# A change to a kernel

A Trainium2 kernel in raw Bass. Each change is traced through the code before it is run; then its result is given, and at the end why.

## The inputs

From the reference program:

~~~python
D_MODEL = 1024
BATCH = 1
SEQ = 2048
DEPTH = 1
N_MIXERS = 2
N_POOL_LAYERS = (DEPTH + N_MIXERS - 1) // N_MIXERS
N_LRU_LAYERS = DEPTH // N_MIXERS
N_META = 16
POOL_WINDOWS = (2, 4, 8, 16)
N_POOL_GROUPS = len(POOL_WINDOWS)
POOL_GROUP = D_MODEL // N_POOL_GROUPS
LRU_WIDTH = D_MODEL
LRU_HEADS = 4
LRU_HEAD_DIM = LRU_WIDTH // LRU_HEADS
LRU_C = 8.0
CONV_WIDTH = 4
CONV_LEFT = 1
N_DIRS = 2
N_EXPERTS = 16
CAPACITY_FACTOR = 2
D_EXPERT = 2048
RMS_EPS = 1e-6
kernel_name = "hybrid_pool_rglru_ec_moe_encoder"
_drawn_inputs = setup_inputs
def setup_inputs(seed: int = 0) -> dict:
    key = jax.random.key(seed)
    ks = jax.random.split(key, 20)
    f32 = jnp.float32
    nrm = lambda k, s: jax.random.normal(k, s, f32)
    R, H, hd = LRU_WIDTH, LRU_HEADS, LRU_HEAD_DIM
    a8 = jax.random.uniform(ks[12], (N_LRU_LAYERS, N_DIRS, R), f32, 0.9, 0.999)
    s = a8 ** (1.0 / LRU_C)
    lam = jnp.log(s) - jnp.log1p(-s)
    return {
        "x": nrm(ks[0], (BATCH, SEQ, D_MODEL)),
        "meta_tokens": nrm(ks[1], (N_META, D_MODEL)),
        "norm_mix": 1.0 + 0.02 * nrm(ks[2], (DEPTH, D_MODEL)),
        "norm_ffn": 1.0 + 0.02 * nrm(ks[3], (DEPTH, D_MODEL)),
        "norm_final": 1.0 + 0.02 * nrm(ks[4], (D_MODEL,)),
        "pool_w": nrm(ks[5], (N_POOL_LAYERS, N_POOL_GROUPS, POOL_GROUP, POOL_GROUP)) * POOL_GROUP ** -0.5,
        "pool_scale": 1.0 + 0.02 * nrm(ks[6], (N_POOL_LAYERS, D_MODEL)),
        "lru_w_in": nrm(ks[7], (N_LRU_LAYERS, D_MODEL, 2 * R)) * D_MODEL ** -0.5,
        "lru_conv_w": nrm(ks[8], (N_LRU_LAYERS, CONV_WIDTH, R)) * CONV_WIDTH ** -0.5,
        "lru_conv_b": 0.01 * nrm(ks[9], (N_LRU_LAYERS, R)),
        "lru_w_gates": nrm(ks[10], (N_LRU_LAYERS, N_DIRS, 2, H, hd, hd)) * hd ** -0.5,
        "lru_b_gates": 0.01 * nrm(ks[11], (N_LRU_LAYERS, N_DIRS, 2, H, hd)),
        "lru_lambda": lam,
        "lru_w_out": nrm(ks[13], (N_LRU_LAYERS, R, D_MODEL)) * R ** -0.5,
        "router_w": nrm(ks[14], (DEPTH, D_MODEL, N_EXPERTS)) * D_MODEL ** -0.5,
        "moe_w_gate": nrm(ks[15], (DEPTH, N_EXPERTS, D_MODEL, D_EXPERT)) * D_MODEL ** -0.5,
        "moe_w_up": nrm(ks[16], (DEPTH, N_EXPERTS, D_MODEL, D_EXPERT)) * D_MODEL ** -0.5,
        "moe_w_down": nrm(ks[17], (DEPTH, N_EXPERTS, D_EXPERT, D_MODEL)) * D_EXPERT ** -0.5,
    }
def setup_inputs(seed=0):
    import zlib
    import numpy as np
    out = dict(_drawn_inputs(seed))
    spreads = {}
    factors = {'meta_tokens': 6.924,
     'norm_mix': 3.501,
     'norm_ffn': 4.969,
     'norm_final': 2.862,
     'pool_scale': 3.45}
    for name, (base, spread) in spreads.items():
        noise = np.random.default_rng([zlib.crc32(name.encode()), seed]).standard_normal(out[name].shape)
        drawn = base * np.exp(spread * noise) if base else spread * noise
        out[name] = __import__('jax').numpy.asarray(drawn.astype(out[name].dtype))
    for name, factor in factors.items():
        out[name] = (out[name] * factor).astype(out[name].dtype)
    return out
~~~

## The kernel

This version passes the check below. Parts that the changes do not touch are left out, as marked.

~~~python
from contextlib import ExitStack
import numpy as np
import concourse.bass as bass
from concourse import mybir
D = 1024
SEQ = 2048
META = 16
T = SEQ + META
NE = 16
CAP = 2 * T // NE
F = 2048
WINDOWS = (2, 4, 8, 16)
G = len(WINDOWS)
GD = D // G
EPS = 1e-6
P = 128
KD = D // P
KF = F // P
HALO = 8
STEP = P - 2 * HALO
NT = -(-(T - 2 * HALO) // STEP)
LAST = T - P
# ... lines 23 to 28 stand in the diff
LEFT = CAP - 256
TOK_BLOCKS = ((0, 128), (128, 128), (256, LEFT))
SMALL_ROWS = KD * LEFT
PICKED = 256 + SMALL_ROWS
def tile_start(c):
    return min(STEP * c, LAST)
def tile_valid(c):
    lo = 0 if c == 0 else (HALO if c < NT - 1 else tile_start(NT - 2) + P - HALO - LAST)
    hi = P if c == NT - 1 else P - HALO
    return lo, hi
def constant_columns():
    cols = {}
# ... lines 41 to 47 stand in the diff
def constants():
    cols, n = constant_columns()
    a = np.zeros((P, n), np.float32)
    def put(name, v):
        a[:, cols[name][0]:cols[name][1]] = np.asarray(v, np.float32).reshape(P, -1)
    pool = np.zeros((P, 3, G, P), np.float64)
    for kind, start in enumerate((0, STEP, LAST)):
        for g, win in enumerate(WINDOWS):
            for j in range(P):
# ... lines 57 to 59 left out
                pool[rows, kind, g, j] += 1.0 / (hi - lo)
                pool[j, kind, g, j] -= 1.0
    put("pool", pool)
    put("ident", np.eye(P))
    k = np.arange(P)
    put("tri", -(k[:, None] >= k[None, :]).astype(np.float32))
    put("same_expert", (k[:, None] % NE) == (k[None, :] % NE))
    put("first", k[:, None] == np.arange(NE)[None, :])
    slots = np.append(np.arange(256), 256 + np.arange(SMALL_ROWS) % LEFT)
    put("slots", np.broadcast_to(slots - SLOT0, (P, PICKED)))
    reset = np.ones((P, NE, NT))
    reset[:, :, 0] = 0
    put("reset", reset)
    valid = np.zeros((P, NT))
    tok = np.zeros((P, NT))
    for c in range(NT):
        lo, hi = tile_valid(c)
        valid[lo:hi, c] = 1
        tok[:, c] = tile_start(c) + k
    put("valid", valid)
    put("valid_m1", valid - 1)
# ... lines 81 to 86 stand in the diff
    return a
def encoder_kernel(nc: bass.Bass, x, meta_tokens, norm_mix, norm_ffn, norm_final, pool_w, pool_scale,
                   router_w, moe_w_gate, moe_w_up, moe_w_down, consts, out):
    f32, f32r = mybir.dt.float32, mybir.dt.float32r
    bf16, i32 = mybir.dt.bfloat16, mybir.dt.int32
# ... lines 92 to 94 left out
    ds = bass.ds
    cols, NCONST = constant_columns()
    POOL_COLS = cols["pool"][1]
    h_acc = nc.dram_tensor("h_acc", [T, D], f32, kind="Internal").ap()
# ... lines 99 to 104 stand in the diff
    down_v = moe_w_down[0].rearrange("e (k p) d -> e p k d", p=P)
    ctx = ExitStack()
    with ctx:
        def sb(name, shape, dt, where=ctx):
            return where.enter_context(nc.sbuf_tensor(name, shape, dt))
        def sem(name):
            return ctx.enter_context(nc.semaphore(name))
        raw = sb("raw", [P, 4, 8 * 256], f32)
        w_hi = sb("w_hi", [P, 4, 8, P], f32r)
        w_lo = sb("w_lo", [P, 4, 8, P], f32r)
# ... lines 115 to 122 stand in the diff
        need = sb("need", [P, NE], f32)
        rank = sb("rank", [P, 2, NE, NT], f32)
        chosen = sb("chosen", [P, NE, NT], f32)
        place = sb("place", [P, NE, NT], f32)
        reset = sb("reset", [P, NE * NT], f32)
        chunk = sb("chunk", [P, 1], f32)
# ... lines 129 to 137 left out
        pw = sb("pw", [P, KD, GD], f32, phase1)
        pw_hi = sb("pw_hi", [P, KD, GD], f32r, phase1)
        pw_lo = sb("pw_lo", [P, KD, GD], f32r, phase1)
        nmix = sb("nmix", [P, KD], f32, phase1)
# ... lines 142 to 155 left out
        phase2 = ExitStack()
        lg = sb("lg", [P, NT, NE], f32, phase2)
        peak = sb("peak", [P, NT], f32, phase2)
        total = sb("total", [P, NT], f32, phase2)
        aff = sb("aff", [P, NC24, NE], f32, phase2)
        aff_t = sb("aff_t", [P, 3 * P], f32, phase2)
        aff_top = sb("aff_top", [P, 3 * P], bf16, phase2)
        above = sb("above", [P, 3, 3 * P], f32, phase2)
        above_b = sb("above_b", [P, 3, 3 * P], bf16, phase2)
        count = sb("count", [P, 3], f32, phase2)
        offsets = sb("offsets", [P, 4 * (PAIRS + 1)], i32, phase2)
        flips = sb("flips", [P, 3], i32, phase2)
        base = sb("base", [P, 1], i32, phase2)
# ... lines 169 to 175 stand in the diff
        gates = sb("gates", [P, 3], f32)
        part = sb("part", [P, 3], f32)
        fin = sb("fin", [P, 3, 3], f32)
        idx_now = sb("idx_now", [P, 3], i32)
        gates_now = sb("gates_now", [P, 3], f32)
        idx_small = sb("idx_small", [P, 1], i32)
        idx_chunk = sb("idx_chunk", [P, 1], i32)
        picks = sb("picks", [P, 20, PICKED], bf16)
        x_hi = sb("x_hi", [P, KD, CAP], f32r)
        x_lo = sb("x_lo", [P, KD, CAP], f32r)
        hid_hi = sb("hid_hi", [P, KF, CAP], f32r)
        hid_lo = sb("hid_lo", [P, KF, CAP], f32r)
        silu = sb("silu", [P, 4, CAP], f32)
        hid = sb("hid", [P, 2, CAP], f32)
        x_rows = sb("x_rows", [P, 3, D], f32)
        y_t = sb("y_t", [P, KD, CAP], f32)
        y_rows = sb("y_rows", [P, 3, D], f32)
        y_left = sb("y_left", [P, KD, LEFT], f32)
        y_small = sb("y_small", [SMALL_ROWS, P], f32)
# ... lines 195 to 203 left out
        bank = ctx.enter_context(nc.psum_tensor("bank", [P, 8, 512], f32))
        def const(name):
            a, b = cols[name]
            return cst[:, a:b]
# ... lines 208 to 213 left out
        loaded_c = sem("loaded_c")
# ... lines 215 to 222 left out
        setup_p = sem("setup_p")
# ... lines 224 to 249 left out
        vals_done = sem("vals_done")
        prefixed = sem("prefixed")
        split_hi = sem("split_hi")
        split_lo = sem("split_lo")
# ... lines 254 to 260 stand in the diff
        x_hi_done = sem("x_hi_done")
        x_lo_done = sem("x_lo_done")
        quarters = sem("quarters")
        silu_done = sem("silu_done")
# ... lines 265 to 270 left out
        y_rows_done = sem("y_rows_done")
# ... lines 272 to 280 left out
        last_placed = sem("last_placed")
        last_added = sem("last_added")
        last_squared = sem("last_squared")
        last_inverted = sem("last_inverted")
# ... lines 285 to 293 stand in the diff
            return bank[:, 4, 0:SMALL_ROWS].rearrange("p (k t) -> p k t", k=KD)
        def x_part(x, i):
            return x[:, 2 * i:2 * i + 2, 0:256] if i < KD // 2 else x[:, :, 256:CAP]
        QE = 48
        FIRST, TURNS, BODY = 3, 3, 4
# ... lines 299 to 303 left out
        def _(sp):
            def load_tile(t, s, rows=None):
                src = x2[ds(STEP * t - META, P), :] if rows is None else rows
                sp.dma_start(h_in[:, s, :], src).then_inc(loaded_h[s], 16)
            sp.dma_start(h_in[0:META, 0, :], meta_tokens).then_inc(loaded_h[0], 16)
            sp.dma_start(h_in[META:P, 0, :], x2[0:P - META, :]).then_inc(loaded_h[0], 16)
            sp.dma_start(cst[:, 0:POOL_COLS], consts[:, 0:POOL_COLS]).then_inc(loaded_pool, 16)
            sp.dma_start(pw[:], pool_w[0].rearrange("g (k p) d -> p (g k) d", p=P)).then_inc(loaded_pw, 16)
            sp.dma_start(pscale[:], pool_scale[0].partition_broadcast(P)).then_inc(loaded_pw, 16)
            with nc.allow_non_contiguous_dma(reason="a column of 128 channels per chunk"):
                sp.dma_start(nmix[:], norm_mix[0].rearrange("(k p) -> p k", p=P)).then_inc(loaded_pw, 16)
            load_tile(1, 1)
            load_tile(2, 2)
            sp.dma_start(nffn[:], norm_ffn[0].partition_broadcast(P)).then_inc(loaded_c, 16)
            sp.dma_start(rw[:], router_w[0].rearrange("(k p) e -> p k e", p=P)).then_inc(loaded_c, 16)
            sp.dma_start(ident[:], consts[:, cols["ident"][0]:cols["ident"][1]]).then_inc(loaded_c, 16)
# ... lines 320 to 325 stand in the diff
            def tile_out(i0, j, load=None):
                if isinstance(j, int):
                    lo, hi = tile_valid(i0)
                    row0 = tile_start(i0)
# ... lines 330 to 333 left out
                sp.wait_ge(mixed, upto(i0, j, 0))
                sp.dma_start(h_acc[ds(row0 + lo, hi - lo), :], h_mid[lo:hi, s, :]).then_inc(stored_h[s], 16)
                if load is not None:
                    load(i0 + 4 + BODY * j, i0 % 4)
                sp.wait_ge(normed, upto(i0, j, 0))
                sp.dma_start(u_rows[ds(row0 + lo, hi - lo), :], u_out[lo:hi, s, :]).then_inc(stored_u[s], 16)
# ... lines 340 to 343 left out
            with sp.Fori(0, TURNS) as j:
                for r in range(BODY):
                    tile_out(FIRST - 1 + r, j, load_tile)
            def load_piece(view, e, c, s, down=False):
                src = view[e, :, :, c * 256:(c + 1) * 256] if not down else view
                sp.dma_start(raw[:, s, :].rearrange("p (k f) -> p k f", k=8), src).then_inc(loaded_w[s], 16)
# ... lines 350 to 354 left out
            def gate_up_pieces(e, col, at):
                for n, view in enumerate((gate_v, up_v, gate_v, up_v)):
                    sp.wait_ge(split_lo, at + 2 * n)
                    src = view[ds(e, 1), :, :, ds(col + 256 * (n // 2), 256)]
# ... lines 359 to 361 left out
            def expert_pieces(n):
                with sp.Fori(1, 4) as b:
                    gate_up_pieces(n, 512 * b, QE * n + 8 * b - 6)
                for m in range(8):
                    sp.wait_ge(split_lo, QE * n + 32 + 2 * m - 6)
                    src = down_v[ds(n, 1), :, (m % 2) * 8:(m % 2) * 8 + 8, (m // 2) * 256:(m // 2) * 256 + 256]
                    sp.dma_start(raw[:, m % 4, :].rearrange("p (k f) -> p k f", k=8),
                                 src.rearrange("o p k f -> (o p) k f"))\
                      .then_inc(loaded_w[m % 4], 16)
            with sp.Fori(0, NE - 1) as n:
# ... lines 372 to 375 left out
        def _(pool):
            nc.gpsimd.memset(carrier[:], 0.0).then_inc(carrier_set, 1)
            pool.wait_ge(carrier_set, 1)
            nc.gpsimd.memset(ones[:], 1.0).then_inc(setup_p, 1)
            nc.gpsimd.memset(ones_b[:], 1.0).then_inc(setup_p, 1)
            nc.gpsimd.memset(slot[:], NEG_SLOT).then_inc(setup_p, 1)
# ... lines 382 to 394 stand in the diff
            def gather():
                for b in range(2):
                    pool.indirect_dma_start(x_rows[:, b, :], None, u_rows,
                                            bass.IndirectOffsetOnAxis(ap=idx[:, b:b + 1], axis=0))\
                        .then_inc(gathered, 16)
                pool.indirect_dma_start(x_left[0:SMALL_ROWS, :], None, u_chunks,
                                        bass.IndirectOffsetOnAxis(ap=idx_chunk[0:SMALL_ROWS, :], axis=0))\
                    .then_inc(gathered, 16)
            for a in range(3):
                pool.wait_ge(split_hi, a + 1)
# ... lines 405 to 434 stand in the diff
                    pool.indirect_dma_start(h_acc, bass.IndirectOffsetOnAxis(ap=idx_now[:, b:b + 1], axis=0),
                                            y_rows[:, b, :], None, compute_op=ALU.add).then_inc(scattered, 16)
                pool.indirect_dma_start(h_chunks, bass.IndirectOffsetOnAxis(ap=idx_small[0:SMALL_ROWS, :], axis=0),
                                        y_small[:], None, compute_op=ALU.add).then_inc(scattered, 16)
            pool.wait_ge(scattered, 48 * (NE - 1))
            for b, (_, k) in enumerate(TOK_BLOCKS):
                pool.indirect_dma_start(h_rows[0:k, b, :], None, h_acc,
                                        bass.IndirectOffsetOnAxis(ap=idx[0:k, b:b + 1], axis=0))\
# ... lines 443 to 447 left out
            def invert_final(t, s, turns):
                pool.wait_ge(fin_squared, t + 1)
                nc.gpsimd.tensor_tensor(fin[:, s, 1:2], fin[:, s, 0:1], eps_sum[:, 0:1], ALU.add)\
# ... lines 451 to 461 left out
            nc.gpsimd.tensor_tensor(last_ms[:, 0], half_ss[:, 0], half_ss[:, 1], ALU.add).then_inc(last_setup, 1)
            pool.wait_ge(last_setup, 4)
            nc.gpsimd.tensor_tensor(last_ms[:, 1], last_ms[:, 0], eps_sum[:], ALU.add).then_inc(last_setup, 1)
# ... lines 465 to 476 left out
        def _(act):
            def root(dst, src, done):
                nc.scalar.activation(dst, src, ACT.Sqrt, bias=eps[:, 0:1], scale=1.0 / D).then_inc(done, 1)
# ... lines 480 to 538 left out
            def load_final(t, s):
                nc.scalar.dma_start(x_rows[:, s, :], h_acc[ds(P * t + META, P), :]).then_inc(fin_loaded[s], 16)
# ... lines 541 to 545 left out
            def store_final(t, s):
                act.wait_ge(fin_scaled, t + 1)
                nc.scalar.dma_start(out[0, ds(P * t, P), :], x_rows[:, s, :]).then_inc(fin_stored[s], 16)
# ... lines 549 to 567 left out
            def gate_up(n, b, with_finals=False):
                for q in range(8):
                    split_ahead(n, b, q)
                    fc = 2 * (q // 4) + q % 2
                    if q % 4 < 2:
                        act.wait_ge(quarters, QE * n + 8 * b + q + 1)
                        act.wait_ge(hid_done, KF * n + 4 * b)
                        nc.scalar.activation(silu[:, fc], bank[:, q % 4, 0:CAP], ACT.Silu)\
                          .then_inc(silu_done, 1)
                    else:
                        act.wait_ge(hid_done, KF * n + 4 * b + fc + 1)
                        nc.scalar.activation(hid_hi[:, ds(4 * b + fc, 1)], hid[:, fc % 2:fc % 2 + 1],
                                             ACT.Copy).then_inc(hid_hi_done, 1)
                    if with_finals:
                        finals(q, 3 * b - 3, b - 1, 3)
# ... lines 583 to 589 left out
            def down(n, last=False):
                for q in range(16):
# ... lines 592 to 595 left out
                    if q % 4 >= 2:
# ... lines 597 to 599 left out
                        nc.scalar.activation(y_t[:, m], bank[:, m % 4, 0:CAP], ACT.Copy).then_inc(y_t_done, 1)
# ... lines 601 to 606 left out
            with act.Fori(0, NE - 1) as n:
# ... lines 608 to 611 left out
                act.wait_ge(list_kept, 3 * n + 3)
                for f in range(5):
                    act.wait_ge(y_turned, 5 * n + f + 1)
                    b_, half = f % 2, f // 2
                    if f < 4:
                        dst, src = y_rows[:, b_, half * 512:half * 512 + 512], bank[:, 4 + f, :]
                        gate = gates_now[:, b_:b_ + 1]
                    else:
                        dst, src = y_small[:], bank[0:SMALL_ROWS, 4, 0:P]
                        gate = gates_now[0:SMALL_ROWS, 2:3]
                    nc.scalar.activation(dst, src, ACT.Copy, scale=gate).then_inc(y_rows_done, 1)
# ... lines 623 to 632 left out
        def _(dve):
            nc.vector.memset(eps[:], EPS).then_inc(setup_v, 1)
            def make_band(i0, j, a):
                s = (i0 + a) % 4
                kind = 1 if not isinstance(j, int) else {0: 0, NT - 1: 2}.get(i0 + a, 1)
# ... lines 638 to 642 left out
                nc.vector.tensor_scalar(band[:, s % 2, :], const("pool")[:, kind * G * P:(kind + 1) * G * P],
                                        inv1[:, s:s + 1], None, ALU.mult).then_inc(banded, 1)
            def step(i0, j):
# ... lines 646 to 649 left out
                if here(1):
                    s = (i0 + 1) % 2
                    dve.wait_ge(pooled_hi_done, upto(i0, j, 1))
                    nc.vector.tensor_tensor(pooled_lo[:, s, :], two_banks(0), pooled_hi[:, s, :].bitcast(f32),
                                            ALU.subtract).then_inc(pooled_lo_done, 1)
                if here(-1):
# ... lines 656 to 662 left out
                    nc.vector.scalar_tensor_tensor(out=u_out[:, s % 2, :], in0=h_mid[:, s % 2, :],
                                                   scalar=inv2[:, s:s + 1], in1=nffn[:], op0=ALU.mult,
                                                   op1=ALU.mult).then_inc(normed, 1)
                if here(0):
# ... lines 667 to 671 left out
                    nc.vector.tensor_tensor(h_mid[:, s, :], two_banks(2), h_in[:, i0 % 4, :],
                                            ALU.add).then_inc(mixed, 1)
# ... lines 674 to 676 left out
            for k in range(KD):
                g = k // 2
                nc.vector.scalar_tensor_tensor(out=pw[:, k, :], in0=pw[:, k, :], scalar=nmix[:, k:k + 1],
                                               in1=pscale[:, g * GD:(g + 1) * GD], op0=ALU.mult,
                                               op1=ALU.mult).then_inc(weights_scaled, 1)
            step(-1, 0)
            for k in range(0, KD, 4):
                dve.wait_ge(weights_hi, k // 4 + 1)
                nc.vector.tensor_tensor(pw_lo[:, k:k + 4], pw[:, k:k + 4], pw_hi[:, k:k + 4].bitcast(f32),
                                        ALU.subtract).then_inc(pw_split, 1)
            for i in range(FIRST):
                if i == 1:
                    dve.wait_ge(loaded_c, 16 * SMALL)
# ... lines 690 to 696 left out
            def link(ins):
                chain[0] += 1
                ins.then_inc(route_v, 1)
                dve.wait_ge(route_v, chain[0])
# ... lines 701 to 704 left out
            dve.wait_ge(setup_p, 8)
            link(nc.vector.memset(aff[:, NT:NC24, :], -1.0))
            link(nc.vector.tensor_copy(offsets[:], const("offsets")))
# ... lines 708 to 711 left out
            nc.vector.tensor_tensor(lg[:], logits, over_experts(peak[:]), ALU.subtract).then_inc(shifted, 1)
# ... lines 713 to 722 left out
            def search(b, values, marks):
                dve.wait_ge(route_v, 2 * b + chain[0])
                for k in range(3):
                    nc.vector.tensor_scalar(marks[:, k], values[:], cand[:, k + 1:k + 2].bitcast(f32), None,
                                            ALU.is_ge, ALU.add, accum_out=count[:, k:k + 1]).then_inc(counted, 1)
                dve.wait_ge(summed, b + 1)
                nc.vector.scalar_tensor_tensor(out=flips[:], in0=bank[:, 5, 0:3], scalar=CAP - 0.5,
                                               in1=const("worth")[:, ds(3 * b, 3)], op0=ALU.is_ge,
                                               op1=ALU.mult).then_inc(thr_ready, 1)
# ... lines 732 to 745 left out
            nc.vector.tensor_scalar(thr_diag[:], const("first"), cand[:, 0:1].bitcast(f32), None, ALU.mult)\
# ... lines 747 to 750 left out
            nc.vector.tensor_tensor(picked[:, 0], by_expert(aff[:, 0:NT, :]), thr_b, ALU.is_gt)\
              .then_inc(picked_done, 1)
            nc.vector.tensor_tensor(picked[:, 1], by_expert(aff[:, 0:NT, :]), thr_b, ALU.is_equal)\
              .then_inc(picked_done, 1)
            def find_slots(e0, e1):
                n = (e1 - e0) * NT
                span = slice(e0 * NT, e1 * NT)
                es = slice(e0, e1)
                for k in range(2):
                    link(nc.vector.tensor_tensor_scan(tile_cum[:, k, es].rearrange("p e c -> p (e c)"),
                                                      reset[:, 0:n], bank[:, 2 + k, span], 0.0,
                                                      ALU.mult, ALU.add))
                for k in range(2):
                    link(nc.vector.tensor_tensor(rank[:, k, es].rearrange("p e c -> p (e c)"), bank[:, k, span],
                                                 tile_cum[:, k, es].rearrange("p e c -> p (e c)"), ALU.add))
                link(nc.vector.tensor_scalar(need[:, es], tile_cum[:, 0, es, NT - 1], -1.0, float(CAP),
                                             ALU.mult, ALU.add))
                need_b = need[:, es].unsqueeze(2).broadcast_to([P, e1 - e0, NT])
                link(nc.vector.tensor_tensor(chosen[:, es], rank[:, 1, es], need_b, ALU.is_lt))
                link(nc.vector.tensor_tensor(chosen[:, es], chosen[:, es], picked[:, 1, es], ALU.mult))
# ... lines 771 to 801 stand in the diff
                                        w_hi[:, a % 4].bitcast(f32), ALU.subtract).then_inc(split_lo, 1)
            def rest_of_x(i, count_):
                dve.wait_ge(x_hi_done, count_)
                nc.vector.tensor_tensor(x_part(x_lo, i), turned_x(i), x_part(x_hi, i).bitcast(f32),
# ... lines 806 to 813 stand in the diff
            def final_tile(t, s):
                dve.wait_ge(fin_inverted, t + 1)
# ... lines 816 to 822 stand in the diff
                        dve.wait_ge(quarters, QE * n + 8 * b + q + 1)
                        dve.wait_ge(silu_done, KF * n + 4 * b + fc + 1)
                        nc.vector.tensor_tensor(hid[:, fc % 2], silu[:, fc], bank[:, q % 4, 0:CAP],
                                                ALU.mult).then_inc(hid_done, 1)
                    split_rest(QE * n + 8 * b + q + 3, q + 3)
                    if q % 4 >= 2:
                        dve.wait_ge(hid_hi_done, KF * n + 4 * b + fc + 1)
                        col = ds(4 * b + fc, 1)
# ... lines 831 to 839 stand in the diff
                with dve.Fori(0, 4) as b:
                    gate_up(n, b)
                for q in range(16):
                    split_rest(QE * n + 32 + q + 3, q + 3)
# ... lines 844 to 850 stand in the diff
                        read_list(n + 1)
                    if 8 <= q < 8 + XT:
                        rest_of_x(q - 8, XT * n + XT + q - 7)
                dve.wait_ge(y_t_done, 8 * n + 8)
# ... lines 855 to 862 stand in the diff
            nc.vector.scalar_tensor_tensor(out=idx_out[:], in0=idx[:], scalar=-float(META), in1=meta_far[:],
                                           op0=ALU.add, op1=ALU.add).then_inc(last_placed, 1)
# ... lines 865 to 871 stand in the diff
                dve.wait_ge(y_turned, 5 * n + f + 1)
                nc.vector.scalar_tensor_tensor(out=y_rows[0:k, b, cols_], in0=bank[0:k, 4 + f % 4, :],
                                               scalar=gates[0:k, b:b + 1], in1=h_rows[0:k, b, cols_],
                                               op0=ALU.mult, op1=ALU.add).then_inc(last_added, 1)
# ... lines 876 to 886 left out
            for b, (_, k) in enumerate(TOK_BLOCKS):
                nc.vector.scalar_tensor_tensor(out=y_rows[0:k, b, :], in0=y_rows[0:k, b, :],
                                               scalar=last_inv[0:k, b:b + 1], in1=nfin[0:k, :],
                                               op0=ALU.mult, op1=ALU.mult).then_inc(last_scaled, 1)
        @block.tensor
        def _(pe):
            def mm(dst, lhs, rhs, start, stop):
                return nc.tensor.matmul(dst, lhs, rhs, start=start, stop=stop)
# ... lines 895 to 897 left out
            def turn_rows(i0, j):
# ... lines 899 to 902 left out
                for k in range(KD):
                    last = turn_block(bank[:, 4 + k // 4, (k % 4) * P:(k % 4 + 1) * P],
                                      u_out[:, s, k * P:(k + 1) * P])
                last.then_inc(turned, 1)
            def step(i0, j):
# ... lines 908 to 912 left out
                if here(1):
# ... lines 914 to 917 left out
                    for k in range(KD):
                        g = k // 2
                        last = mm(bank[:, k // 4, (k % 4) * P:(k % 4 + 1) * P], h_in[:, s, k * P:(k + 1) * P],
                                  band[:, s % 2, g * P:(g + 1) * P], True, True)
                    last.then_inc(pooled, 1)
                if here(-3):
                    pe.wait_ge(turned_out, upto(i0, j, -3))
                    for k in range(KD):
                        last = mm(bank[:, 6, ds(NE * (i0 - 3) + (BODY * NE) * j, NE)], u_t[:, k * P:(k + 1) * P],
                                  rw[:, k, :], k == 0, k == KD - 1)
                    last.then_inc(routed, 1)
                if here(0):
# ... lines 930 to 935 left out
                    for g in range(G):
                        dst = bank[:, 2 + g // 2, (g % 2) * GD:(g % 2 + 1) * GD]
                        terms = [(p, w, k) for k in (2 * g, 2 * g + 1)
                                 for p, w in ((pooled_hi, pw_hi), (pooled_hi, pw_lo), (pooled_lo, pw_hi))]
                        for n, (p, w, k) in enumerate(terms):
                            last = mm(dst, p[:, s, k * P:(k + 1) * P], w[:, k, :], n == 0, n == len(terms) - 1)
                    last.then_inc(projected, 1)
                if here(-2) and not tail:
                    turn_rows(i0, j)
            for i in range(-1, FIRST):
                if i == 2:
                    pe.wait_ge(loaded_c, 16 * SMALL)
                step(i, 0)
            with pe.Fori(0, TURNS) as j:
                for r in range(BODY):
# ... lines 951 to 957 stand in the diff
                                  aff[:, 8 * b:8 * b + 8, :].rearrange("p c e -> p (c e)"))
            last.then_inc(aff_t_done, 1)
            with pe.Fori(0, PAIRS) as b:
                pe.wait_ge(counted, 3 * b + 3)
                mm(bank[:, 5, 0:3], const("same_expert"), count[:], True, True).then_inc(summed, 1)
            pe.wait_ge(thr_ready, PAIRS + 1)
            mm(bank[:, 5, 0:NE], ones[:], thr_diag[:], True, True).then_inc(thr_spread, 1)
            for k in range(2):
                pe.wait_ge(picked_done, k + 1)
# ... lines 967 to 989 stand in the diff
                        last = turn_block(bank[:, 4 + i, at:at + P], x_rows[:, b, k * P:(k + 1) * P])
                last.then_inc(x_turned, 1)
            def turn_left(m):
                pe.wait_ge(x_lo_done, XT * m + 1)
                turn_block(bank[:, 4, 0:P], x_left[:]).then_inc(x_turned, 1)
            def products(dst, slot4, rhs_hi, rhs_lo, start, stop):
                for k in range(8):
                    mm(dst, w_hi[:, slot4, k], rhs_hi[:, k], start and k == 0, False)
                    mm(dst, w_hi[:, slot4, k], rhs_lo[:, k], False, False)
# ... lines 999 to 1005 stand in the diff
            turn_left(0)
            pe.wait_ge(x_lo_done, XT)
            def gate_up(n, b):
                done = KF * n + 4 * b
                for q in range(8):
                    fc = 2 * (q // 4) + q % 2
                    pe.wait_ge(split_lo, QE * n + 8 * b + q + 1)
                    pe.wait_ge(silu_done if q % 4 < 2 else hid_done, done + max(fc - 1, 0))
                    products(bank[:, q % 4, 0:CAP], q % 4, x_hi, x_lo, True, True).then_inc(quarters, 1)
            def down_quarter(n, q):
# ... lines 1016 to 1025 left out
                products(bank[:, m % 4, 0:CAP], q % 4, hid_hi[:, half], hid_lo[:, half],
                         first_half, not first_half).then_inc(quarters, 1)
            def turn_y(n, b, half, to):
                s0, k = TOK_BLOCKS[b]
                pe.wait_ge(y_t_done, 8 * n + 4 * half + 4)
                for m in range(4):
                    last = turn_block(bank[0:k, to, m * P:(m + 1) * P], y_t[:, 4 * half + m, s0:s0 + k])
                last.then_inc(y_turned, 1)
# ... lines 1034 to 1040 stand in the diff
                        pe.wait_ge(gathered, 48 * n + 96)
                        turn_pair(0, n + 1)
                        turn_pair(1, n + 1)
                    if 8 <= q < 10:
                        turn_pair(q - 6, n + 1)
# ... lines 1046 to 1050 left out
                pe.wait_ge(y_rows_done, 5 * n + 1)
                pe.wait_ge(y_left_done, n + 1)
                turn_block(bank[0:SMALL_ROWS, 4, 0:P], y_left[:].rearrange("p m t -> p (m t)"))\
                    .then_inc(y_turned, 1)
            with pe.Fori(0, 4) as b:
                gate_up(NE - 1, b)
            pe.wait_ge(y_rows_done, 5 * (NE - 1))
# ... lines 1058 to 1084 left out
~~~

## The check

Each version is built for the chip and then run in the instruction-level simulator with its race detector on. The run must end, and the outputs must be finite and agree with the reference within bounds. A version can fail by a data race, a semaphore race, a deadlock, NaN or inf, wrong values, a read of memory that it has not written, or a refusal by the build. The simulator fills memory that was never written with NaN and refuses most reads of bytes that still belong to an earlier tile.

## Change 1, to the kernel above

~~~diff
--- before.py
+++ after.py
@@ -23,6 +23,7 @@
 NC24 = 24
 NFIN = SEQ // P
 NEG_SLOT = -1000.0
+FAR = 4096
 SLOT0 = CAP // 2
 NBITS = 30
 PAIRS = NBITS // 2
@@ -41,7 +42,7 @@
     at = 0
     for name, n in (("pool", 3 * G * P), ("ident", P), ("tri", P), ("same_expert", P), ("first", NE),
                     ("slots", PICKED), ("reset", NE * NT), ("valid", NT), ("valid_m1", NT),
-                    ("tok_hi", NT), ("tok_lo", NT), ("chunk", 1), ("worth", 3 * PAIRS), ("offsets", 4 * (PAIRS + 1))):
+                    ("tok_hi", NT), ("tok_lo", NT), ("chunk", 1), ("far", 1), ("tok", NT), ("worth", 3 * PAIRS), ("offsets", 4 * (PAIRS + 1))):
         cols[name] = (at, at + n)
         at += n
     return cols, at
@@ -81,6 +82,8 @@
     put("tok_hi", tok // 16)
     put("chunk", k // LEFT)
     put("tok_lo", tok % 16)
+    put("tok", tok)
+    put("far", FAR + k)
     low = 4.0 ** np.arange(PAIRS - 1, -1, -1)
     put("worth", np.broadcast_to(low[:, None] * [1, 3, 1], (P, PAIRS, 3)))
     put("offsets", np.broadcast_to(np.append(low, 0)[:, None] * [0, 1, 2, 3], (P, PAIRS + 1, 4)))
@@ -99,6 +102,7 @@
     h_chunks = h_acc.rearrange("t (m c) -> (t m) c", c=P)
     u_rows = nc.dram_tensor("u_rows", [T, D], f32, kind="Internal").ap()
     u_chunks = u_rows.rearrange("t (m c) -> (t m) c", c=P)
+    list_rows = nc.dram_tensor("list_rows", [CAP, 2], i32, kind="Internal").ap()
     x2 = x[0]
     gate_v = moe_w_gate[0].rearrange("e (k p) f -> e p k f", p=P)
     up_v = moe_w_up[0].rearrange("e (k p) f -> e p k f", p=P)
@@ -115,8 +119,14 @@
         ident = sb("ident", [P, P], f32)
         nfin = sb("nfin", [P, D], f32)
         iota = sb("iota", [P, PICKED], bf16)
-        slot = sb("slot", [P, NE, 20], f32)
-        vals = sb("vals", [P, NE, 20, 5], bf16)
+        slot = sb("slot", [P, 20], f32)
+        vals = sb("vals", [P, 20, 5], bf16)
+        slot_rows = sb("slot_rows", [P, NE, NT], i32)
+        aff_kept = sb("aff_kept", [P, NE, NT], f32)
+        slot_now = sb("slot_now", [P, NT], i32)
+        pair_now = sb("pair_now", [P, NT, 2], i32)
+        listed_rows = sb("listed_rows", [P, 3, 2], i32)
+        far = sb("far", [P, 1], f32)
         listed = sb("listed", [P, 3, 5], f32)
         picked = sb("picked", [P, 2, NE, NT], bf16)
         tile_cum = sb("tile_cum", [P, 2, NE, NT], f32)
@@ -169,7 +179,7 @@
         cand = sb("cand", [P, 4], i32, phase2)
         thr_diag = sb("thr_diag", [P, NE], f32, phase2)
         thr = sb("thr", [P, NE], f32, phase2)
-        rest = sb("rest", [P, NT, NE], f32, phase2)
+        rest = sb("rest", [P, NT], f32, phase2)
         phase2.close()
         phase12.close()
         idx = sb("idx", [P, 3], i32)
@@ -254,7 +264,13 @@
         picks_done = sem("picks_done")
         listed_ps = sem("listed_ps")
         list_v = sem("list_v")
+        list_ready = sem("list_ready")
         list_kept = sem("list_kept")
+        aff_saved = sem("aff_saved")
+        slotted = sem("slotted")
+        list_copied = sem("list_copied")
+        list_sent = sem("list_sent")
+        list_read = sem("list_read")
         carrier_set = sem("carrier_set")
         gathered = sem("gathered")
         x_turned = sem("x_turned")
@@ -285,9 +301,9 @@
         last_scaled = sem("last_scaled")
         last_stored = sem("last_stored")
         block = ctx.enter_context(nc.Block())
-        SMALL = 7
+        SMALL = 8
         XT = KD // 2 + 1
-        LV = 6
+        READS = 3
         def turned_x(i):
             if i < KD // 2:
                 return bank[:, 4 + i, :].rearrange("p (k t) -> p k t", k=2)
@@ -320,6 +336,8 @@
             load_tile(3, 3)
             with nc.allow_non_contiguous_dma(reason="a column"):
                 sp.dma_start(chunk[:], consts[:, cols["chunk"][0]:cols["chunk"][1]]).then_inc(loaded_c, 16)
+            with nc.allow_non_contiguous_dma(reason="a column"):
+                sp.dma_start(far[:], consts[:, cols["far"][0]:cols["far"][1]]).then_inc(loaded_c, 16)
             sp.dma_start(reset[:], consts[:, cols["reset"][0]:cols["reset"][1]]).then_inc(loaded_c, 16)
             sp.dma_start(cst[:, POOL_COLS:], consts[:, POOL_COLS:]).then_inc(loaded_c, 16)
             sp.dma_start(nfin[:], norm_final.partition_broadcast(P)).then_inc(loaded_c, 16)
@@ -382,13 +400,14 @@
             nc.gpsimd.memset(vals[:], 0.0).then_inc(setup_p, 1)
             nc.gpsimd.memset(listed[:], 0.0).then_inc(setup_p, 1)
             nc.gpsimd.memset(x_left[:], 0.0).then_inc(setup_p, 1)
+            nc.gpsimd.memset(listed_rows[:], 0).then_inc(setup_p, 1)
             pool.wait_ge(loaded_c, 16 * SMALL)
             nc.gpsimd.tensor_copy(tri_b[:], const("tri")).then_inc(setup_p, 1)
             nc.gpsimd.tensor_copy(iota[:], const("slots")).then_inc(setup_p, 1)
-            pool.wait_ge(setup_p, 8)
+            pool.wait_ge(setup_p, 9)
             for k, name in enumerate(("tok_hi", "tok_lo")):
-                nc.gpsimd.tensor_copy(vals[:, 0:NE, 0:NT, k],
-                                      const(name).unsqueeze(1).broadcast_to([P, NE, NT])).then_inc(vals_done, 1)
+                nc.gpsimd.tensor_copy(vals[:, 0:NT, k], const(name)).then_inc(vals_done, 1)
+            nc.gpsimd.tensor_copy(pair_now[:, :, 0], const("tok")).then_inc(list_copied, 1)
             def carry_wait():
                 nc.gpsimd.tensor_tensor(carrier[:, 0:1], carrier[:, 1:2], carrier[:, 1:2], ALU.mult)\
                   .then_inc(carrier_set, 1)
@@ -405,30 +424,57 @@
                 nc.gpsimd.tensor_tensor(w_lo[:, a], quarter_view(a // 2, a % 2), w_hi[:, a].bitcast(f32),
                                         ALU.subtract).then_inc(split_lo, 1)
             pool.wait_ge(aff_turned, 1)
-            src = aff[:, 0:NT, :]
+            src = aff[:, 0:NT, 0]
             for k in range(3):
-                dst = vals[:, 0:NE, 0:NT, 2 + k].rearrange("p e c -> p c e")
+                dst = vals[:, 0:NT, 2 + k]
                 nc.gpsimd.tensor_copy(dst, src).then_inc(vals_done, 1)
                 if k < 2:
                     pool.wait_ge(vals_done, 3 + 2 * k)
                     nc.gpsimd.tensor_tensor(rest[:], src, dst, ALU.subtract).then_inc(vals_done, 1)
                     pool.wait_ge(vals_done, 4 + 2 * k)
                     src = rest[:]
+            nc.gpsimd.tensor_copy(aff_kept[:].rearrange("p e c -> p c e"), aff[:, 0:NT, :]).then_inc(aff_saved, 1)
+            def send_list(n):
+                pool.wait_ge(list_copied, 2 * n + 1)
+                nc.gpsimd.tensor_copy(slot_now[:], slot_rows[:, ds(n + 1, 1), :].rearrange("p a c -> p (a c)"))\
+                  .then_inc(list_copied, 1)
+                nc.gpsimd.tensor_copy(pair_now[:, :, 1].bitcast(f32),
+                                      aff_kept[:, ds(n + 1, 1), :].rearrange("p a c -> p (a c)"))\
+                  .then_inc(list_copied, 1)
+                pool.wait_ge(list_copied, 2 * n + 3)
+                pool.wait_ge(carrier_set, 4 * n + 1)
+                carry_wait()
+                for c in range(NT):
+                    pool.indirect_dma_start(list_rows, bass.IndirectOffsetOnAxis(ap=slot_now[:, c:c + 1], axis=0),
+                                            pair_now[:, c, :], None, bounds_check=CAP - 1, oob_is_err=False)\
+                        .then_inc(list_sent, 16)
+                pool.wait_ge(list_sent, 16 * NT * n + 16 * NT)
+                pool.wait_ge(carrier_set, 4 * n + 2)
+                carry_wait()
+                with nc.allow_non_contiguous_dma(reason="a list of pairs"):
+                    pool.dma_start(listed_rows[:, 0:2, :], list_rows[0:256, :].rearrange("(b p) v -> p b v", p=P))\
+                        .then_inc(list_read, 16)
+                    for t in range(LEFT):
+                        pool.dma_start(listed_rows[t:SMALL_ROWS:LEFT, 2, :],
+                                       list_rows[256 + t].partition_broadcast(KD)).then_inc(list_read, 16)
             for s in range(2):
                 tiles = len(range(s, NT, 2))
                 pool.wait_ge(stored_u[s], 16 * tiles)
                 pool.wait_ge(stored_h[s], 16 * tiles)
-            pool.wait_ge(list_v, LV)
+            pool.wait_ge(list_ready, 3)
             gather()
+            pool.wait_ge(slotted, 1)
+            pool.wait_ge(aff_saved, 1)
             with pool.Fori(0, NE - 1) as n:
-                pool.wait_ge(list_v, LV * n + 2 * LV)
-                pool.wait_ge(carrier_set, 2 * n + 1)
+                send_list(n)
+                pool.wait_ge(list_ready, 3 * n + 6)
+                pool.wait_ge(carrier_set, 4 * n + 3)
                 pool.wait_ge(x_turned, XT * n + XT)
                 carry_wait()
                 gather()
                 pool.wait_ge(y_rows_done, 5 * n + 5)
                 pool.wait_ge(list_kept, 3 * n + 3)
-                pool.wait_ge(carrier_set, 2 * n + 2)
+                pool.wait_ge(carrier_set, 4 * n + 4)
                 pool.wait_ge(scattered, 48 * n)
                 carry_wait()
                 for b in range(2):
@@ -771,31 +817,45 @@
                 link(nc.vector.tensor_tensor(chosen[:, es], chosen[:, es], picked[:, 0, es], ALU.add))
                 link(nc.vector.tensor_tensor(place[:, es], rank[:, 1, es], need_b, ALU.min))
                 link(nc.vector.tensor_tensor(place[:, es], place[:, es], rank[:, 0, es], ALU.add))
-                link(nc.vector.scalar_tensor_tensor(out=place[:, es], in0=place[:, es], scalar=-NEG_SLOT - SLOT0,
-                                                    in1=chosen[:, es], op0=ALU.add, op1=ALU.mult))
-                link(nc.vector.tensor_scalar(slot[:, es, 0:NT], place[:, es], NEG_SLOT, None, ALU.add))
+                if e0 == 0:
+                    link(nc.vector.scalar_tensor_tensor(out=place[:, es], in0=place[:, es],
+                                                        scalar=-NEG_SLOT - SLOT0, in1=chosen[:, es],
+                                                        op0=ALU.add, op1=ALU.mult))
+                    link(nc.vector.tensor_scalar(slot[:, 0:NT], place[:, 0], NEG_SLOT, None, ALU.add))
+                else:
+                    link(nc.vector.scalar_tensor_tensor(out=place[:, es], in0=place[:, es], scalar=far[:, 0:1],
+                                                        in1=chosen[:, es], op0=ALU.subtract, op1=ALU.mult))
+                    nc.vector.tensor_scalar(slot_rows[:, es], place[:, es], far[:, 0:1], None, ALU.add)\
+                      .then_inc(slotted, 1)
             dve.wait_ge(prefixed, 4)
             find_slots(0, 1)
-            def pick(e, c0):
+            def pick(c0):
                 for c in range(5):
-                    src = slot[:, ds(e, 1), ds(c0 + c, 1)].rearrange("p a b -> p (a b)")
-                    nc.vector.tensor_scalar(picks[:, ds(c0 + c, 1), :], iota[:].unsqueeze(1), src, None,
+                    nc.vector.tensor_scalar(picks[:, ds(c0 + c, 1), :], iota[:].unsqueeze(1),
+                                            slot[:, c0 + c:c0 + c + 1], None,
                                             ALU.is_equal).then_inc(picks_done, 1)
-            def read_list(m):
-                dve.wait_ge(listed_ps, m + 1)
+            def read_first_list():
+                dve.wait_ge(listed_ps, 1)
                 nc.vector.tensor_copy(listed[:, 0:2], bank[:, 6, 0:10].rearrange("p (b v) -> p b v", v=5))\
                   .then_inc(list_v, 1)
                 nc.vector.tensor_copy(listed[0:SMALL_ROWS, 2], bank[0:SMALL_ROWS, 6, 10:15]).then_inc(list_v, 1)
-                dve.wait_ge(list_v, LV * m + 2)
+                dve.wait_ge(list_v, 2)
                 nc.vector.tensor_tensor(part[:], listed[:, :, 4], listed[:, :, 3], ALU.add).then_inc(list_v, 1)
-                dve.wait_ge(gathered, 48 * m)
                 nc.vector.scalar_tensor_tensor(out=idx[:], in0=listed[:, :, 0], scalar=16.0,
                                                in1=listed[:, :, 1], op0=ALU.mult, op1=ALU.add)\
-                  .then_inc(list_v, 1)
-                dve.wait_ge(list_v, LV * m + 4)
+                  .then_inc(list_ready, 1)
+                dve.wait_ge(list_ready, 1)
                 nc.vector.scalar_tensor_tensor(out=idx_chunk[:], in0=idx[:, 2:3], scalar=float(KD),
-                                               in1=chunk[:], op0=ALU.mult, op1=ALU.add).then_inc(list_v, 1)
-                nc.vector.tensor_tensor(gates[:], part[:], listed[:, :, 2], ALU.add).then_inc(list_v, 1)
+                                               in1=chunk[:], op0=ALU.mult, op1=ALU.add).then_inc(list_ready, 1)
+                dve.wait_ge(list_v, 3)
+                nc.vector.tensor_tensor(gates[:], part[:], listed[:, :, 2], ALU.add).then_inc(list_ready, 1)
+            def read_list(m):
+                dve.wait_ge(list_read, 16 * READS * m)
+                dve.wait_ge(gathered, 48 * m)
+                nc.vector.tensor_copy(idx[:], listed_rows[:, :, 0]).then_inc(list_ready, 1)
+                nc.vector.scalar_tensor_tensor(out=idx_chunk[:], in0=listed_rows[:, 2, 0:1], scalar=float(KD),
+                                               in1=chunk[:], op0=ALU.mult, op1=ALU.add).then_inc(list_ready, 1)
+                nc.vector.tensor_copy(gates[:], listed_rows[:, :, 1].bitcast(f32)).then_inc(list_ready, 1)
             def split_rest(q, a):
                 dve.wait_ge(split_hi, q + 1)
                 nc.vector.tensor_tensor(w_lo[:, a % 4], quarter_view(a // 2 % 4, a % 2),
@@ -806,8 +866,8 @@
                                         ALU.subtract).then_inc(x_lo_done, 1)
             dve.wait_ge(vals_done, 7)
             for c0 in (0, 5, 10, 15):
-                pick(0, c0)
-            read_list(0)
+                pick(c0)
+            read_first_list()
             find_slots(1, NE)
             for i in range(XT):
                 rest_of_x(i, i + 1)
@@ -816,7 +876,7 @@
                 nc.vector.scalar_tensor_tensor(out=x_rows[:, s, :], in0=x_rows[:, s, :],
                                                scalar=fin[:, s, 2:3],
                                                in1=nfin[:], op0=ALU.mult, op1=ALU.mult).then_inc(fin_scaled, 1)
-            def gate_up(n, b, last=False, with_finals=False):
+            def gate_up(n, b, with_finals=False):
                 for q in range(8):
                     fc = 2 * (q // 4) + q % 2
                     if q % 4 >= 2:
@@ -831,9 +891,6 @@
                         nc.vector.tensor_tensor(hid_lo[:, col], hid[:, fc % 2:fc % 2 + 1],
                                                 hid_hi[:, col].bitcast(f32), ALU.subtract)\
                           .then_inc(hid_lo_done, 1)
-                    if q == 3 and not last:
-                        dve.wait_ge(listed_ps, n + 1)
-                        pick(n + 1, 5 * b)
                     if with_finals and q in (0, 2, 4):
                         final_tile(3 * b - 3 + q // 2, q // 2)
             with dve.Fori(0, NE - 1) as n:
@@ -844,7 +901,7 @@
                     if q == 0:
                         dve.wait_ge(scattered, 48 * n)
                         dve.wait_ge(y_rows_done, 5 * n)
-                        dve.wait_ge(list_v, LV * n + LV)
+                        dve.wait_ge(list_ready, 3 * n + 3)
                         nc.vector.tensor_copy(idx_now[:], idx[:]).then_inc(list_kept, 1)
                         nc.vector.tensor_copy(gates_now[:], gates[:]).then_inc(list_kept, 1)
                         nc.vector.tensor_copy(idx_small[:], idx_chunk[:]).then_inc(list_kept, 1)
@@ -855,8 +912,8 @@
                 dve.wait_ge(y_turned, 5 * n)
                 nc.vector.tensor_copy(y_left[:], y_t[:, :, 256:CAP]).then_inc(y_left_done, 1)
             n = NE - 1
-            gate_up(n, 0, last=True)
-            dve.wait_ge(list_v, LV * NE)
+            gate_up(n, 0)
+            dve.wait_ge(list_ready, 3 * NE)
             nc.vector.tensor_scalar(meta_far[:], idx[:], float(META), 4096.0, ALU.is_lt, ALU.mult)\
               .then_inc(last_placed, 1)
             dve.wait_ge(last_placed, 1)
@@ -865,7 +922,7 @@
             nc.vector.tensor_scalar(nfin[:], nfin[:], float(D) ** 0.5, None, ALU.mult).then_inc(last_placed, 1)
             dve.wait_ge(last_placed, 3)
             with dve.Fori(1, 4) as b:
-                gate_up(n, b, last=True, with_finals=True)
+                gate_up(n, b, with_finals=True)
             def add_last(f):
                 half, b, k = f // 3, f % 3, TOK_BLOCKS[f % 3][1]
                 cols_ = slice(half * 512, half * 512 + 512)
@@ -951,7 +1008,7 @@
                     step(FIRST + r, j)
             for i in range(FIRST + BODY * TURNS, NT + 3):
                 step(i, 0)
-            pe.wait_ge(setup_p, 8)
+            pe.wait_ge(setup_p, 9)
             pe.wait_ge(aff_turned, 1)
             for b in range(3):
                 last = turn_block(bank[:, 7, b * P:(b + 1) * P],
@@ -967,23 +1024,19 @@
                 src = picked[:, k].rearrange("p e c -> p (e c)")
                 mm(bank[:, k, 0:NT * NE], tri_b[:], src, True, True).then_inc(prefixed, 1)
                 mm(bank[:, 2 + k, 0:NT * NE], ones_b[:], src, True, True).then_inc(prefixed, 1)
-            def make_list(e, m):
-                first = isinstance(m, int)
-                if not first:
-                    pe.wait_ge(picks_done, 20 * m + 20)
-                    pe.wait_ge(y_rows_done, 5 * m - 5)
+            def make_first_list():
                 for b, (s0, n) in enumerate(TOK_BLOCKS):
                     if b == 2:
                         n = SMALL_ROWS
                     for c in range(NT):
-                        if first and b == 0 and c % 5 == 0:
+                        if b == 0 and c % 5 == 0:
                             pe.wait_ge(picks_done, c + 5)
-                        v = vals[:, ds(e, 1), c, :].rearrange("p a v -> p (a v)")
-                        last = mm(bank[0:n, 6, 5 * b:5 * b + 5], picks[:, c, s0:s0 + n], v, c == 0, c == NT - 1)
+                        last = mm(bank[0:n, 6, 5 * b:5 * b + 5], picks[:, c, s0:s0 + n], vals[:, c, :],
+                                  c == 0, c == NT - 1)
                 last.then_inc(listed_ps, 1)
             def turn_pair(i, m):
-                if i == 2:
-                    pe.wait_ge(list_v, LV * m + 2)
+                if i == 2 and isinstance(m, int):
+                    pe.wait_ge(list_v, 2)
                 for k in (2 * i, 2 * i + 1):
                     for b in range(2):
                         at = k % 2 * 256 + b * P
@@ -999,7 +1052,7 @@
                     last = mm(dst, w_lo[:, slot4, k], rhs_hi[:, k], False, stop and k == 7)
                 return last
             pe.wait_ge(vals_done, 7)
-            make_list(0, 0)
+            make_first_list()
             pe.wait_ge(gathered, 48)
             for i in range(KD // 2):
                 turn_pair(i, 0)
@@ -1034,7 +1087,6 @@
             with pe.Fori(0, NE - 1) as n:
                 with pe.Fori(0, 4) as b:
                     gate_up(n, b)
-                make_list(n + 1, n + 1)
                 for q in range(16):
                     down_quarter(n, q)
                     if q == 7:
~~~

### Trace

1. Hunks in order.
- `FAR = 4096`; constant columns "far" (1) and "tok" (19) and their values.
- DRAM tensor `list_rows` [258, 2] i32.
- `slot` and `vals` shrink to one expert. New tiles: `slot_rows`, `aff_kept`, `slot_now`, `pair_now`, `listed_rows`, `far`. `rest` shrinks.
- New semaphores `list_ready`, `aff_saved`, `slotted`, `list_copied`, `list_sent`, `list_read`. `SMALL` 7 to 8, `READS = 3`, `LV` gone.
- SP: one load of `far`.
- Pool: memset of `listed_rows`, `setup_p` 9, `pair_now` token column, `aff_kept` copy, `send_list`, carrier counts 4n.
- DVE: `find_slots` forks, `pick` loses its expert, first and later lists are read differently, in-loop picks go.
- PE: `make_list` leaves the loop, with its waits on `picks_done` and `y_rows_done`; `turn_pair` waits on `list_v` only for m = 0.

2. Setup counts. `loaded_c` gets nffn, rw, ident, chunk, far, reset, cst, nfin: 8 = `SMALL`. `setup_p` gets ones, ones_b, slot, vals, listed, x_left, listed_rows, tri_b, iota: 9. DVE still has `dve.wait_ge(setup_p, 8)`. Does it miss anything? The ninth increment is `iota`, first read in `pick`, after `dve.wait_ge(vals_done, 7)`. Pool passes `pool.wait_ge(setup_p, 9)` before any `vals_done`. `slot` is third in the queue. All increments come from one queue, so the meaning of 8 is fixed. Closed.

3. `vals_done`: two token columns give 2; copy 3, subtract 4, copy 5, subtract 6, copy 7. The waits 3, 4, 5, 6 match `3 + 2 * k` and `4 + 2 * k`. `src = aff[:, 0:NT, 0]` is expert 0, the only expert `vals` serves.

4. Aliasing. `aff` and `cst` lie in memory reused later. Two new Pool reads are outside `vals_done`: `const("tok")` into `pair_now`, and `aff` into `aff_kept`. The first precedes every later `vals_done` instruction in the Pool queue; each Q7 core takes its share in order (the Trainium skill, GPSIMD Engine Reference), so count 7 implies that this read ended. The second comes after count 7. Which tile may lie over `aff`? If `cst` alone fills phase12 (the declaration is left out), `cst` is 2718 columns, 10872 bytes. `lg`, `peak`, `total` add about 1.4 KB, so `aff` covers about 12.3 to 13.8 KB. In the same region the small tiles and `picks` (20*272*2 = 10880 bytes) end near 11.2 KB, and `x_hi` follows to about 19.4 KB. The DVE pick writes therefore miss `aff`, and more in phase12 would only push it higher. `x_hi` is written after `x_turned`, which needs `gathered` 48, issued by Pool behind the `aff_kept` copy. The order rests on the Pool queue, not on `aff_saved`, which is awaited after the first gather. A residual risk remains because the placement is left out.

5. Slot values. For experts 1 to 15: `(place - far) * chosen + far`. A chosen token gives place 0..257; any other gives 4096 + p. All are exact in fp32. Chosen tokens total CAP: those above the threshold plus the first `need` ties, with `place = min(rank1, need) + rank0` unique. All 258 rows of `list_rows` are therefore written for each expert, once each. Values above 257 fall to `bounds_check=CAP - 1, oob_is_err=False`. The skill's warning about repeated scatter indices does not bite, since in-range slots are unique across all 19 DMAs.

6. `find_slots(1, NE)` ends with an unlinked write to `slot_rows` that increments `slotted`; its input was linked. `far` is a [P,1] f32 pointer scalar in SBUF, legal on DVE. For e0 = 0, `slot` is written by a linked instruction before `pick`.

7. `send_list`, n = 0: `list_copied` is 1 from the token column; two copies give 3 = 2n+3. n = 7: wait 15, end 17. n = 14: wait 29, end 31. Carrier: memset 1; waits 4n+1, +2, +3, +4, each followed by one increment, leave 5 = 4(1)+1; n = 14 ends at 61. `list_sent` adds 304 a trip, waited in full before the read of `list_rows`. Overwriting `slot_now` and `pair_now` next trip follows that wait. `slot_rows` and `aff_kept` are covered by `slotted` and `aff_saved` before the loop.

8. Reading back: one DMA for 256 rows, `LEFT` = 2 for the rest: 48 per trip, matching `16 * READS * m` at m = n+1. `listed_rows[t:SMALL_ROWS:LEFT, 2, :]` has 8 partitions stepping two in dim 0, fed by row 256+t. Partition p must hold slot 256 + p%2, as "slots" and `chunk = k // LEFT` require; it does. Rows 16 and up of block 2 stay at the memset zero. The partition step is in dim 0, where the skill's DMA page wants it.

9. Reuse. Can trip n+1 scatter over `list_rows` or load `listed_rows` while trip n is still read? Pool waits `list_ready, 3 * n + 6`, raised by all three DVE reads, themselves behind `list_read`. Closed. `idx` and `idx_chunk` are overwritten after `gathered, 48 * m`. The earlier `idx_now`, `gates_now`, `idx_small` copies are in the same DVE queue at q = 0, with split waits on ACT between. `list_ready`: 3 + 15*3 = 48 = `3 * NE`.

10. The removed PE wait. `make_list` carried `y_rows_done, 5 * m - 5` = 5n, protecting banks 4 to 7 from new writes while ACT reads the previous expert's rows. Is `turn_pair(0, n + 1)` now free to overwrite them? It waits `gathered, 48 * n + 96`. That gather is Pool's trip n, after Pool's trip n-1 passed `y_rows_done, 5 * n`. For n = 0 there are no rows. Closed. Bank 6 has no list in the loop, so the conditional `list_v` wait suffices. `down_quarter` cannot have relied on `make_list` for banks 0 to 3, as the last expert runs without it.

11. Cycle check. DVE `read_list(n+1)` needs Pool's `send_list(n)`, which needs only Pool's own counts once trip n-1 ended. Trip n-1 ends on `y_rows_done` 5n and `list_kept` 3n, which DVE trip n already needs at q = 0. The first gather is issued before `slotted` is awaited, and DVE reaches `find_slots(1, NE)` after `listed_ps` 1. No cycle.

12. Space: `slot` and `vals` drop 4480 bytes to 280, and the new tiles add about 2.7 KB, so the permanent total falls.

13. Weighing. Counts, slot mapping and bank protection all close. The riskiest new access is the late Pool read of `aff`; it is held by Pool order ahead of `gather()` and the `gathered` to `x_turned` chain, with some doubt left by the hidden layout. The forecast is a pass, with a data race as the likeliest failure.

Verdict before the run: it passes the check (chance of passing: 76 in 100).

### Result

The version failed with a data race.

~~~text
RaceCondition: Single-core race (core 0)
WRITE(x_hi) without proper synchronization with prior op READ(aff) which is Pool instruction #27, but this WRITE is only synchronized with Pool instructions through #26.
Prior Instruction I-430 :  PL TensorCopy out=[dt.float32@aff_kept_set:[[304, 128], [1, 19], [19, 16]]] in=[dt.float32@aff_set:[[384, 128], [1, 304]]]  update:S[aff_saved]++1
Current Instruction I-887 : ACT Activation wait:S[x_turned]>=2 out=[dt.float32r@x_hi_set+516:[[2064, 128], [258, 2], [1, 256]]] in=[dt.float32@bank_set+2560:[[4096, 128], [1, 512]], 0, 1, 0] func=ActivationFunctionType.Copy  update:S[x_hi_done]++1
~~~

## Trying a fix

Step 4 found the pair: the late Pool read of `aff` and the ACT write of `x_hi`. Its closure fails. Pool #27 signals only `aff_saved`, while the `x_turned` chain proves #26. The wait must precede the first `gather()`.

~~~diff
--- before.py
+++ after.py
@@ -463,7 +463,7 @@
                 pool.wait_ge(stored_h[s], 16 * tiles)
             pool.wait_ge(list_ready, 3)
+            pool.wait_ge(aff_saved, 1)
             gather()
             pool.wait_ge(slotted, 1)
-            pool.wait_ge(aff_saved, 1)
             with pool.Fori(0, NE - 1) as n:
                 send_list(n)
~~~

Completion of the `aff_kept` copy now precedes issue of the first gather, so `gathered`, `x_turned` and the ACT write follow it. The count is 1 and Pool itself raises it earlier, so no deadlock is added, and space is unchanged. The loop still starts behind the same wait. The remaining risk is a fault hidden behind this one, in the scatters through `list_rows` or the final part left out; the loop counts close, so a pass is likelier. Chance of passing: 82 in 100.

The patched version failed with a data race.

~~~text
RaceCondition: Single-core race (core 0)
WRITE(idx) without proper synchronization with prior op READ(idx) which is DVE instruction #352, but this WRITE is only synchronized with DVE instructions through #348.
Prior Instruction I-2147 : DVE TensorCopy wait:S[list_ready]>=R[DVE_tmp_2144] out=[dt.int32@idx_now_set:[[3, 128], [1, 3]]] in=[dt.int32@idx_set:[[3, 128], [1, 3]]]  update:S[list_kept]++1
Current Instruction I-2156 : DVE TensorCopy wait:S[gathered]>=R[DVE_tmp_2152] out=[dt.int32@idx_set:[[3, 128], [1, 3]]] in=[dt.int32@listed_rows_set:[[6, 128], [2, 3]]]  update:S[list_ready]++1
~~~

### A second try, on top of the first

The first fault is gone: the run is past the `x_hi` write, and a race it hid now shows. The message names two DVE instructions. I-2147, DVE #352, reads `idx` into `idx_now` at q = 0; I-2156 in `read_list` overwrites `idx` with only #348 proved complete. Step 9 took queue order and the ACT split waits as enough. The former `read_list` waited on its own `list_v` count, `LV * m + 2`, raised behind the three keeping copies; the change dropped that wait. `list_read` and `gathered` do not depend on the trip's copies. The same slip exposes `gates` and `idx_chunk`, read by the next two copies. A repair must await all three: `list_kept` reaches 3n + 3, which is 3 * m for m = n + 1. One wait at the head of `read_list` covers every overwrite.

~~~diff
--- before.py
+++ after.py
@@ -851,4 +851,5 @@
                 nc.vector.tensor_tensor(gates[:], part[:], listed[:, :, 2], ALU.add).then_inc(list_ready, 1)
             def read_list(m):
+                dve.wait_ge(list_kept, 3 * m)
                 dve.wait_ge(list_read, 16 * READS * m)
                 dve.wait_ge(gathered, 48 * m)
~~~

The three copies stand earlier in the same DVE trip and raise `list_kept` to 3 * m, so the wait proves the reads of `idx`, `gates` and `idx_chunk` complete and cannot deadlock. Later increments come behind it in the DVE queue, so the count cannot be disturbed. No space is used. The risk left is a third hidden fault in the later trips or the final part; the printed counts there close, which favours a pass. Chance of passing: 84 in 100.

The patched version passed the check.

The run confirms both waits together; the patched version was not run on a chip. The patch removes both reported races. The second wait may do no more than quiet the check: the DVE queue is strict FIFO and two further copies stand between the reported read of `idx` and its overwrite, so damage from that pair on a chip looks unlikely. The patch gives up issuing the first gather while the `aff_kept` copy runs, and starting `read_list` while the keeping copies are unfinished. No run tested `gates` or `idx_chunk` alone. "The wait must precede the first `gather()`" is too strong: PE waiting for `aff_saved` before `turn_pair(0, 0)` would also order the `x_hi` write.

## Why change 1 failed

Issuing a Pool DMA does not prove an earlier Pool compute instruction complete: the message shows the checker applying this, and the Trainium skill's GPSIMD Engine Reference says that consecutive Pool instructions are no barrier between cores. Before the change, count 7 of `vals_done` covered the Pool reads of `aff`. The second run applies a like rule on DVE: queue order does not prove a read complete before an overwrite. Formerly `list_v` did.

On a chip, picks, matmuls and a DMA of about 2 µs lie between, so actual damage looks unlikely; not run.

The trace in hindsight. Step 4 went wrong, and step 13 repeated it. It reached the exact pair, then closed it with "which needs `gathered` 48, issued by Pool behind the `aff_kept` copy". It assumed that a DMA issued behind a compute instruction proves that instruction finished. It even noted that `aff_saved` is awaited only after that gather, which was the finding itself.

The printed code hints otherwise: in `send_list`, `pool.wait_ge(list_copied, 2 * n + 3)` stands between the two copies and the DMAs that read them. In the loop, gathers, scatters and the list DMAs stand behind `carry_wait()`, a compute instruction on `carrier_set` paired with a `pool.wait_ge(carrier_set, ...)`. The first `gather()` has no such wait on `aff_saved`. The doubt was put on the layout, although the layout estimate already gave the overlap and only the ordering was open.

Step 9 made a second slip. It named the overwrite of `idx` and the earlier copies, and relied on "the same DVE queue" and on split waits on ACT. No split wait stands between them: `read_list(n + 1)` follows the three keeping copies directly in the `q == 0` branch. It did not ask what the dropped wait on `LV * m + 2` had proved about those copies; no wait on `list_kept` stood in its place until the patched version. The counts 48, 304, 61 and 2718 columns recount correctly.

To carry over. When a change adds a Pool read of memory that a later tile reuses, find a wait on that read's own semaphore, or on a later compute instruction of the same cores, or an explicit drain of Pool, on the path to the overwriting engine; a DMA issued afterwards from the Pool queue does not by itself supply it. When a change drops a wait, list every earlier read and write it proved complete, those of the same engine included.
